# A change to a kernel

A Trainium2 kernel in raw Bass. Each change is traced through the code before it is run; then its result is given, and at the end why.

## The inputs

From the reference program:

~~~python
D_MODEL = 1024
BATCH = 1
SEQ = 4096
DEPTH = 1
DEC_BATCH = 1
DEC_SEQ = 64
PAST_LEN = 4096
CHUNK = 64
RET_HEADS = 4
RET_DK = D_MODEL // 8
RET_DV = D_MODEL // 8
RET_WIDTH = RET_HEADS * RET_DV
ATT_HEAD_DIM = 64
ATT_Q_HEADS = (D_MODEL // 2) // ATT_HEAD_DIM
ATT_KV_HEADS = 2
ATT_GROUP = ATT_Q_HEADS // ATT_KV_HEADS
ATT_WIDTH = ATT_Q_HEADS * ATT_HEAD_DIM
WINDOW = 128
MIX_WIDTH = RET_WIDTH + ATT_WIDTH
IN_WIDTH = (2 * RET_HEADS * RET_DK + RET_HEADS * RET_DV + RET_WIDTH
            + ATT_WIDTH + 2 * ATT_KV_HEADS * ATT_HEAD_DIM + ATT_WIDTH)
ROPE_BASE = 10000.0
NORM_EPS = 1e-6
GN_EPS = 1e-5
kernel_name = "hymba_retention_swa_sink_stream_step"
_drawn_inputs = setup_inputs
def setup_inputs(seed: int = 0) -> dict:
    key = jax.random.key(seed)
    ks = jax.random.split(key, 16)
    f = jnp.float32
    D = D_MODEL
    x_prompt = jax.random.normal(ks[0], (BATCH, SEQ, D), f)
    x_sample = jax.random.normal(ks[1], (DEC_BATCH, DEC_SEQ, D), f)
    c_prompt = jax.random.normal(ks[2], (BATCH, D), f)
    c_sample = jax.random.normal(ks[3], (DEC_BATCH, D), f)
    state_ret = 0.5 * jax.random.normal(ks[4], (DEPTH, DEC_BATCH, RET_HEADS, RET_DK, RET_DV), f)
    cache_k = jax.random.normal(ks[5], (DEPTH, DEC_BATCH, WINDOW, ATT_KV_HEADS, ATT_HEAD_DIM), f)
    cache_v = jax.random.normal(ks[6], (DEPTH, DEC_BATCH, WINDOW, ATT_KV_HEADS, ATT_HEAD_DIM), f)
    norm_g = 1.0 + 0.02 * jax.random.normal(ks[7], (DEPTH, D), f)
    w_ada = 0.5 * jax.random.normal(ks[8], (DEPTH, D, 3 * D), f) * D ** -0.5
    b_ada = 0.01 * jax.random.normal(ks[9], (DEPTH, 3 * D), f)
    w_in = jax.random.normal(ks[10], (DEPTH, D, IN_WIDTH), f) * D ** -0.5
    sink = 0.5 * jax.random.normal(ks[11], (DEPTH, ATT_Q_HEADS), f)
    w_out = jax.random.normal(ks[12], (DEPTH, MIX_WIDTH, D), f) * MIX_WIDTH ** -0.5
    final_g = 1.0 + 0.02 * jax.random.normal(ks[13], (D,), f)
    return {"x_prompt": x_prompt, "x_sample": x_sample, "c_prompt": c_prompt, "c_sample": c_sample,
            "state_ret": state_ret, "cache_k": cache_k, "cache_v": cache_v,
            "norm_g": norm_g, "w_ada": w_ada, "b_ada": b_ada, "w_in": w_in, "sink": sink,
            "w_out": w_out, "final_g": final_g}
def setup_inputs(seed=0):
    import zlib
    import numpy as np
    out = dict(_drawn_inputs(seed))
    spreads = {}
    factors = {'sink': 38.765, 'final_g': 7.524}
    for name, (base, spread) in spreads.items():
        noise = np.random.default_rng([zlib.crc32(name.encode()), seed]).standard_normal(out[name].shape)
        drawn = base * np.exp(spread * noise) if base else spread * noise
        out[name] = __import__('jax').numpy.asarray(drawn.astype(out[name].dtype))
    for name, factor in factors.items():
        out[name] = (out[name] * factor).astype(out[name].dtype)
    return out
~~~

## The kernel

This version passes the check below. Parts that the changes do not touch are left out, as marked.

~~~python
from contextlib import ExitStack
import concourse.bass as bass
from concourse import mybir
F32 = mybir.dt.float32
F32R = mybir.dt.float32r
ALU = mybir.AluOpType
ACT = mybir.ActivationFunctionType
P = 128
D = 1024
KC = D // P
SEQ = 4096
NT = SEQ // P
SAMPLE = NT
HALF = P // 2
COLS = 512
RH = 4
DK = 128
HD = 64
QH = 8
IN_W = 3328
OFF_RQ, OFF_RK, OFF_RV, OFF_RG, OFF_AQ, OFF_KV, OFF_AG = 0, 512, 1024, 1536, 2048, 2560, 2816
KV = 256
NORM_EPS = 1e-6
GN_EPS = 1e-5
GAMMA = [1.0 - 2.0 ** (-5 - h) for h in range(RH)]
SCORE_SCALE = HD ** -0.5
MASKED = -1e30
def build_program(nc, x_prompt, x_sample, c_prompt, c_sample, state_ret, cache_k, cache_v, norm_g, w_ada,
# ... lines 29 to 32 left out
    with ctx:
        def sb(name, shape, dt=F32, where=ctx):
            return where.enter_context(nc.sbuf_tensor(name, shape, dt))
        def sem(name):
            return ctx.enter_context(nc.semaphore(name))
# ... lines 38 to 40 left out
        hh0 = sb("hh0", [P, KC, P], F32R)
        hl0 = sb("hl0", [P, KC, P], F32R)
        xt0 = sb("xt0", [P, D])
        ident = sb("ident", [P, P])
# ... lines 45 to 55 left out
        phase_a = ExitStack()
        stage23 = sb("stage23", [P, 2, 2048], F32, phase_a)
        stage01 = sb("stage01", [P, 2, 2048], F32, phase_a)
# ... lines 59 to 71 left out
        state_s = sb("state_s", [P, COLS], F32, phase_a)
        r_gate = sb("r_gate", [P, COLS], F32, phase_a)
        r_out = sb("r_out", [P, COLS], F32, phase_a)
        yr_t = sb("yr_t", [P, COLS], F32, phase_a)
        decay = sb("decay", [P, COLS], F32, phase_a)
        qdec = sb("qdec", [P, COLS], F32, phase_a)
        tiny_a = sb("tiny_a", [P, 176], F32, phase_a)
# ... lines 79 to 86 left out
        h_scale = tiny_a[:, 108:124].rearrange("p (k c) -> p k c", c=2)
        h_shift = tiny_a[:, 124:140].rearrange("p (k c) -> p k c", c=2)
        mod_rows = s_t
        c_wide = yr_t[:, 0:KC * 32].rearrange("p (k c) -> p k c", k=KC)
        bias_rows = sb("bias_rows", [P, COLS], F32, phase_a)
        phase_a.close()
        wkvh = sb("wkvh", [P, KC, KV], F32R)
        wkvl = sb("wkvl", [P, KC, KV], F32R)
        p_t = sb("p_t", [P, 2, 4, P])
        s_row = sb("s_row", [P, 4, 2 * P])
        o_part = sb("o_part", [P, COLS])
        gate_t = sb("gate_t", [P, COLS])
        ya_f = sb("ya_f", [P, COLS])
        o_part1 = sb("o_part1", [P, COLS])
        out_gate = sb("out_gate", [P, D])
        xt1 = sb("xt1", [P, D])
        yr_in = sb("yr_in", [P, 4, P])
        yh = sb("yh", [P, KC, P], F32R)
        yl = sb("yl", [P, KC, P], F32R)
        aq_row = sb("aq_row", [P, QH, 2, HD], F32R)
        kv_rows = [sb(f"kv_row{u}", [P, 3 * P]) for u in range(2)]
        v_prev = sb("v_prev", [P, P])
# ... lines 109 to 111 left out
        a_gates = [sb(f"a_gate{u}", [P, COLS]) for u in range(2)]
# ... lines 113 to 127 left out
        bank = [ctx.enter_context(nc.psum_tensor(f"bank{i}", [P, COLS], F32)) for i in range(8)]
        za0, za1, xb0, xb1, qs_b, ky_b, out_b, upd_b = bank
        zb0, zb1, zb2, s0_b, s1_b, t0_b, t1_b, pv_b = bank
# ... lines 131 to 135 left out
        w_hi_done, w_lo_done, gate_rows, gate_stored, b_rows_loaded = (
            sem(n) for n in ("w_hi_done", "w_lo_done", "gate_rows", "gate_stored", "b_rows_loaded"))
        x_loaded, rope_loaded, h_stored, yr_stored = (sem(n) for n in ("x_loaded", "rope_loaded", "h_stored", "yr_stored"))
        ssq_done, rstd_mean, rstd_done, xn_done, x_transposed, h_done, hi_done, lo_done = (
            sem(n) for n in ("ssq_done", "rstd_mean", "rstd_done", "xn_done", "x_transposed", "h_done", "hi_done", "lo_done"))
        za_ready = sem("za_ready")
        zq_read, q_done, q_transposed, qt_done, zk_read, k_done, k_transposed, kt_done = (
            sem(n) for n in ("zq_read", "q_done", "q_transposed", "qt_done", "zk_read", "k_done", "k_transposed", "kt_done"))
        q_mul, k_mul = sem("q_mul"), sem("k_mul")
        vdec_done, v_done, rg_tanh, rg_done, s_ready, st_done, out_ready, upd_ready, state_done = (
            sem(n) for n in ("vdec_done", "v_done", "rg_tanh", "rg_done", "s_ready", "st_done", "out_ready",
                             "upd_ready", "state_done"))
        gn_stat_done, gn_mv_done, gn_var_done, gn_rstd_done, gn_done, yr_done, yr_transposed, yrt_done = (
            sem(n) for n in ("gn_stat_done", "gn_mv_done", "gn_var_done", "gn_rstd_done", "gn_done", "yr_done",
                             "yr_transposed", "yrt_done"))
        state_out, wide_set, h_first = sem("state_out"), sem("wide_set"), sem("h_first")
        fixed_loaded, hb_loaded, yr_loaded, cache_loaded, newer_loaded, kv_out = (
            sem(n) for n in ("fixed_loaded", "hb_loaded", "yr_loaded", "cache_loaded", "newer_loaded", "kv_out"))
        xb_loaded = [sem(f"xb{u}_loaded") for u in range(2)]
        y_stored = [sem(f"y{u}_stored") for u in range(2)]
        b_set, b_split, bh_hi, zb_ready = (sem(n) for n in ("b_set", "b_split", "bh_hi", "zb_ready"))
# ... lines 157 to 162 left out
        ag_tanh, ag_done, den_done, rden_done, gate_scaled, gate_turned, ya_done, ya_hi, ya_lo = (
            sem(n) for n in ("ag_tanh", "ag_done", "den_done", "rden_done", "gate_scaled", "gate_turned", "ya_done",
                             "ya_hi", "ya_lo"))
        gate_out = sem("gate_out")
        yr_hi, yr_split, yr_used, o0_ready, o1_ready, o0_read, o1_read, x0_added, x1_added = (
            sem(n) for n in ("yr_hi", "yr_split", "yr_used", "o0_ready", "o1_ready", "o0_read", "o1_read", "x0_added",
                             "x1_added"))
# ... lines 170 to 172 left out
        def wait(eng, s, value):
            if not (isinstance(value, int) and value <= 0):
                eng.wait_ge(s, value)
        def phase_a_over(eng):
            eng.wait_ge(yr_done, SAMPLE + 1)
            eng.wait_ge(yr_stored, 16 * (SAMPLE + 1))
            eng.wait_ge(state_out, 32)
        def heads(ap, n=RH):
            return ap.rearrange("p (h d) -> p h d", h=n)
        w_in_k = w_in.rearrange("(k p) n -> p k n", p=P)
# ... lines 183 to 189 left out
        N_EARLY = len(pieces)
# ... lines 191 to 203 left out
        split_no = {n: i for i, n in enumerate(split_pieces)}
        ada_no = {n: i for i, n in enumerate(n for n, p in enumerate(pieces) if p[0] in ("ada", "gate"))}
        def stage_view(n):
            ap = stages[slot_of[n]]
            if pieces[n][0] == "ada":
                return ap
            width = {"w": COLS, "gate": D, "kv": KV}[pieces[n][0]]
            return ap.rearrange("p (k n) -> p k n", n=width)
        def wait_piece_used(eng, n):
            if n in split_no:
                eng.wait_ge(w_lo_done, split_no[n] + 1)
            else:
                eng.wait_ge(ada_used, ada_no[n] + 1)
        def load_piece(eng, n):
            before = [m for m in range(n) if slot_of[m] == slot_of[n]]
            if before:
                wait_piece_used(eng, before[-1])
            if isinstance(pieces[n][1], list):
                for g, src in enumerate(pieces[n][1]):
                    eng.dma_start(stage_view(n)[g * HD:(g + 1) * HD], src).then_inc(stage_loaded[slot_of[n]], 16)
            else:
                eng.dma_start(stage_view(n), pieces[n][1]).then_inc(stage_loaded[slot_of[n]], 16)
        def arrived(eng, n):
            eng.wait_ge(stage_loaded[slot_of[n]], 16 * turn_of[n])
        def part_of(n, low):
            if pieces[n][0] == "kv":
                return (wkvl if low else wkvh)[:, :, :]
            g, k = pieces[n][2:]
            return (wl if low else wh)[:, g, k:k + 4, :]
        def free_of_phase_a(eng, n):
            if n > N_EARLY:
                eng.wait_ge(za_ready, 4 * SAMPLE + pieces[n][2] + 1)
        def split_hi(act, n):
            arrived(act, n)
            free_of_phase_a(act, n)
            nc.scalar.activation(part_of(n, False), stage_view(n), ACT.Copy).then_inc(w_hi_done, 1)
        def split_lo(dve, n):
            dve.wait_ge(w_hi_done, split_no[n] + 1)
            nc.vector.tensor_tensor(part_of(n, True), stage_view(n), part_of(n, False).bitcast(F32),
                                    ALU.subtract).then_inc(w_lo_done, 1)
        FIRST_W, FIRST_GATE = KC, KC + 8
        B_KV, B_Q, B_GATE, B_OUT, B_OUT_LATE = N_EARLY, N_EARLY + 1, N_EARLY + 3, N_EARLY + 5, N_EARLY + 7
        def phase_tiles(eng, slot, last):
            slot(0, 0)
            slot(0, 1)
            with eng.Fori(1, NT // 2 - 1) as i:
                slot(i, 0)
                slot(i, 1)
            for t in range(NT - 2, last + 1):
                slot(t // 2, t % 2)
        def key_rows(rows, e):
            return rows[:, 0:2 * P].rearrange("p (g e d) -> p g e d", g=2, e=2)[:, :, e, :]
        def cached(rows, half, newer):
            at = slice(HALF * half, HALF * (half + 1))
            of = slice(HALF * newer, HALF * (newer + 1))
            keys = cache_k[of, :].rearrange("p (g d) -> p g d", g=2)
            return [(key_rows(rows, e)[at], keys) for e in range(2)] + [(rows[at, 2 * P:3 * P], cache_v[of, :])]
        def by_pairs(ap):
            return ap.rearrange("p (g j d) -> p j g d", g=2, j=4)
        def static(i):
            return isinstance(i, int)
        @block.sync
        def _(sp):
# ... lines 267 to 291 left out
            def slot(i, u):
# ... lines 293 to 312 left out
                    sp.wait_ge(b_split, 1)
                    sp.dma_start(hf[:, :, :].rearrange("p k r -> p (k r)"), h_dram[1]).then_inc(hb_loaded, 16)
                if not static(i) or t >= 1:
                    wait(sp, yrt_done, t)
                    sp.dma_start(yr_dram[t - 1], yr_t[:, :]).then_inc(yr_stored, 16)
                if static(i) and t == 0:
                    for n in range(FIRST_GATE, N_EARLY):
                        load_piece(sp, n)
# ... lines 321 to 335 left out
                    sp.dma_start(ret_prompt.rearrange("h k v -> k h v"), heads(state[:, :])).then_inc(state_out, 16)
                    for n in range(B_OUT, B_OUT_LATE):
                        load_piece(sp, n)
            phase_tiles(sp, slot, SAMPLE + 1)
            sp.wait_ge(state_done, NT + 1)
            sp.dma_start(ret_sample.rearrange("h k v -> k h v"), heads(state_s[:, :])).then_inc(state_out, 16)
            for n in range(B_OUT_LATE, len(pieces)):
                load_piece(sp, n)
            phase_a_over(sp)
            sp.wait_ge(gate_stored, 32)
            sp.dma_start(yr_in[:, :, :].rearrange("p k r -> p (k r)"), yr_dram[0]).then_inc(yr_loaded, 16)
            sp.dma_start(mask[:, :, :], mask_tab).then_inc(fixed_loaded, 16)
            with nc.allow_non_contiguous_dma(reason="eight sinks, in the heads' order of the pairs"):
                for g in range(2):
# ... lines 350 to 353 left out
            def slot_b(i, u):
# ... lines 355 to 364 left out
                    sp.dma_start(out_gate[:, :], gate_dram[1:2, :].partition_broadcast(P)).then_inc(fixed_loaded, 16)
                if front:
                    if not (static(i) and t == 0):
                        wait(sp, yr_split, t)
                        sp.dma_start(yr_in[:, :, :].rearrange("p k r -> p (k r)"), yr_dram[t]).then_inc(yr_loaded, 16)
                    wait(sp, y_stored[u], 16 * i)
                    if static(i) and t == SAMPLE:
                        wait(sp, pv_ready, 2 * (t - 1))
# ... lines 373 to 397 left out
            sp.wait_ge(state_out, 32)
        @block.gpsimd
        def _(pool):
            nc.gpsimd.memset(c_wide, 0.0).then_inc(wide_set, 1)
            nc.gpsimd.memset(neg_half, -0.5)
            nc.gpsimd.memset(norm_eps, NORM_EPS)
            nc.gpsimd.memset(gn_eps, GN_EPS)
            nc.gpsimd.memset(zero, 0.0).then_inc(const_set, 1)
            nc.gpsimd.memset(state[:, :], 0.0).then_inc(const_set, 1)
            def prep(i, u):
                t = 2 * i + u
                wait(pool, ssq_done, t + 1)
                nc.gpsimd.tensor_tensor(meansq, ssq[:, 0:1], norm_eps, ALU.add).then_inc(rstd_mean, 1)
                wait(pool, rstd_mean, t + 1)
                wait(pool, xn_done, t)
                nc.gpsimd.tensor_tensor(rstd, meansq, neg_half[:, 0:1], ALU.pow).then_inc(rstd_done, 1)
            def slot(i, u):
                t = 2 * i + u
                if not static(i) or t + 1 <= SAMPLE:
                    prep(i + (u + 1) // 2, (u + 1) % 2)
                if not static(i) or t >= 1:
                    wait(pool, gn_mv_done, t)
                    wait(pool, gn_done, t - 1)
                    nc.gpsimd.tensor_tensor(gn_var, gn_mv[:, :, 1], gn_eps, ALU.add).then_inc(gn_var_done, 1)
                    wait(pool, gn_var_done, t)
                    nc.gpsimd.tensor_tensor(gn_rstd, gn_var, neg_half[:, 0:4], ALU.pow).then_inc(gn_rstd_done, 1)
                if static(i) and t == NT - 2:
                    pool.wait_ge(xn_done, NT)
                    nc.gpsimd.memset(xt0[0:HALF, :], 0.0).then_inc(b_set, 1)
            pool.wait_ge(const_set, 2)
            prep(0, 0)
# ... lines 429 to 467 left out
        def _(act):
            act.wait_ge(c_loaded, 48)
            nc.scalar.activation(c_th, c_in, ACT.Tanh, scale=0.5).then_inc(c_tanh, 1)
            def square(i, u):
                t = 2 * i + u
                wait(act, x_loaded, 16 * (t + 1))
                wait(act, x_transposed, t)
                wait(act, rstd_mean, t)
                nc.scalar.activation(xn[:, :], xt0[:, :], ACT.Square, scale=D ** -0.5, accum_out=ssq[:, 0:1]).then_inc(ssq_done, 1)
# ... lines 477 to 490 left out
            def slot(i, u):
# ... lines 492 to 504 left out
                if front:
                    wait(act, vdec_done, t + 1)
                    wait(act, out_ready, t)
                    nc.scalar.activation(v_row[:, :], za0[:, :], ACT.Copy).then_inc(v_done, 1)
                if static(i) and t == SAMPLE + 1:
                    for n in range(B_OUT, B_OUT_LATE):
                        split_hi(act, n)
                if back:
                    wait(act, yr_transposed, t)
                    wait(act, yr_stored, 16 * (t - 1))
                    nc.scalar.activation(yr_t[:, :], ky_b[:, :], ACT.Copy).then_inc(yrt_done, 1)
                if front:
                    wait(act, k_transposed, t + 1)
                    wait(act, s_ready, t)
                    nc.scalar.activation(k_t[:, :], ky_b[:, :], ACT.Copy).then_inc(kt_done, 1)
                    wait(act, za_ready, 4 * t + 4)
                    wait(act, yr_done, t)
                    nc.scalar.activation(r_gate[:, :], za1[:, :], ACT.Tanh, scale=0.5).then_inc(rg_tanh, 1)
                if static(i) and t == NT - 2:
# ... lines 524 to 532 left out
            def softmax(i, u, half):
                t = 2 * i + u
                n = 2 * t + half + 1
                wait(act, bias_done, n)
                for j in range(4):
                    h = 4 * half + j
                    nc.scalar.activation(s_row[:, j, :], s_row[:, j, :], ACT.Exp, bias=s_bias[:, h:h + 1],
                                         scale=SCORE_SCALE, accum_out=row_sum[:, h:h + 1])
                wait(act, sarg_done, n)
                nc.scalar.activation(sink_exp[:, 4 * half:4 * half + 4], sink_arg[:, 4 * half:4 * half + 4],
                                     ACT.Exp).then_inc(exp_done, 1)
            def p_out(i, u, half):
                t = 2 * i + u
                wait(act, p_transposed, 2 * t + half + 1)
                wait(act, pv_ready, 2 * t + half)
                nc.scalar.activation(p_t[:, 0].rearrange("p b r -> p (b r)"), t0_b[:, :], ACT.Copy).then_inc(pt0_done, 1)
            def slot_b(i, u):
                t = 2 * i + u
# ... lines 551 to 553 left out
                if front:
                    wait(act, zb_ready, 3 * t + 1)
                    wait(act, pv_ready, 2 * (t - 1))
                    wait(act, v_shifted, t - 1)
                    lo = HALF if static(i) and t == SAMPLE else 0
                    keys = zb0[lo:P, 0:P].rearrange("p (g d) -> p g d", g=2).unsqueeze(2).to_broadcast([P - lo, 2, 2, HD])
                    nc.scalar.activation(kv_rows[u][lo:P, 0:2 * P].rearrange("p (g e d) -> p g e d", g=2, e=2), keys, ACT.Copy)
                    nc.scalar.activation(kv_rows[u][lo:P, 2 * P:3 * P], zb0[lo:P, P:2 * P], ACT.Copy).then_inc(kv_done, 1)
                if back:
                    softmax(*prev, 0)
                if front:
                    wait(act, zb_ready, 3 * t + 2)
                    wait(act, qk_transposed, t)
                    wait(act, aqt_done, t)
                    nc.scalar.activation(aq_row[:, :, 0, :].rearrange("p (j g) d -> p j g d", g=2), by_pairs(zb1[:, :]),
                                         ACT.Copy).then_inc(aq_hi, 1)
                if back:
                    p_out(*prev, 0)
                    softmax(*prev, 1)
                if front:
                    wait(act, zb_ready, 3 * t + 3)
                    wait(act, gate_turned, t - 1)
                    nc.scalar.activation(a_gates[u][:, :].rearrange("p (j g d) -> p j g d", j=4, g=2), by_pairs(zb2[:, :]),
                                         ACT.Tanh, scale=0.5).then_inc(ag_tanh, 1)
                if static(i) and t == 0:
                    split_hi(act, B_OUT_LATE)
                if back:
                    p_out(*prev, 1)
                    wait(act, gate_turned, t)
                    wait(act, ya_done, t - 1)
                    nc.scalar.activation(gate_t[:, :], s0_b[:, :], ACT.Copy).then_inc(gate_out, 1)
                    wait(act, ya_done, t)
                    wait(act, o1_ready, t - 1)
                    nc.scalar.activation(yh[:, 4:8, :].rearrange("p k r -> p (k r)"), ya_f[:, :], ACT.Copy).then_inc(ya_hi, 1)
                if front:
                    wait(act, qk_transposed, t + 1)
# ... lines 590 to 598 left out
                    nc.scalar.activation(ak_h[:, :, P:2 * P], s1_b[:, 0:2 * P].rearrange("p (g r) -> p g r", g=2),
                                         ACT.Copy).then_inc(ak_hi, 1)
                if static(i) and t == 0:
                    split_hi(act, B_OUT_LATE + 1)
                if back:
# ... lines 604 to 606 left out
                    wait(act, fsum_done, t - 1)
                    nc.scalar.activation(zb2[:, :], xr[:, 0:COLS], ACT.Square, scale=D ** -0.5, accum_out=ssq[:, 0:1]).then_inc(fsq0_done, 1)
                    wait(act, x1_added, t)
                    wait(act, fsq0_done, t)
                    nc.scalar.activation(zb2[:, :], xr[:, COLS:D], ACT.Square, scale=D ** -0.5, accum_out=ssq[:, 1:2]).then_inc(fsq_done, 1)
            phase_tiles(act, slot_b, SAMPLE + 1)
        @block.vector
        def _(dve):
            V = nc.vector
# ... lines 616 to 623 left out
            def normalise(i, u):
                t = 2 * i + u
                wait(dve, rstd_done, t + 1)
                V.tensor_scalar(xn[:, :], xt0[:, :], rstd, None, ALU.mult).then_inc(xn_done, 1)
            def split_h(i, u):
                t = 2 * i + u
                wait(dve, h_done, t + 1)
                wait(dve, za_ready, 4 * (t - 1))
                V.tensor_copy(hhs[u][:, :, :], hf[:, :, :]).then_inc(hi_done, 1)
                wait(dve, hi_done, t + 1)
                V.tensor_tensor(hls[u][:, :, :], hf[:, :, :], hhs[u][:, :, :].bitcast(F32), ALU.subtract).then_inc(lo_done, 1)
            def split_hb(i, u):
                t = 2 * i + u
                wait(dve, hb_loaded, 16 * (t + 1))
                if static(i) and t == 0:
                    dve.wait_ge(za_ready, 4 * (SAMPLE + 1))
                wait(dve, zb_ready, 3 * t)
                V.tensor_copy(hh0[:, :, :], hf[:, :, :]).then_inc(bh_hi, 1)
                wait(dve, bh_hi, t + 1)
                V.tensor_tensor(hl0[:, :, :], hf[:, :, :], hh0[:, :, :].bitcast(F32), ALU.subtract).then_inc(b_split, 1)
            def rotate(t, z, row, zread, mul, done):
                z4 = z[:, :].rearrange("p (h e d) -> p h e d", h=RH, e=2)
                sin = rope[:, 64:192].rearrange("p (e d) -> p e d", e=2).unsqueeze(1).to_broadcast([P, RH, 2, 64])
                cos = rope[:, 0:64].unsqueeze(1).to_broadcast([P, 2 * RH, 64])
                V.tensor_tensor(swap[:, :].rearrange("p (h e d) -> p h e d", h=RH, e=2), z4[:, :, ::-1, :], sin,
                                ALU.mult).then_inc(mul, 1)
                V.tensor_tensor(heads(row[:, :], 8), heads(z[:, :], 8), cos, ALU.mult).then_inc(zread, 1)
                wait(dve, mul, t + 1)
                wait(dve, zread, t + 1)
                V.tensor_tensor(row[:, :], row[:, :], swap[:, :], ALU.add).then_inc(done, 1)
            def slot(i, u):
# ... lines 655 to 675 left out
                if back:
                    wait(dve, out_ready, t)
                    wait(dve, gn_mv_done, t - 1)
                    for h in range(RH):
                        last = V.bn_stats(gn_stats[:, h, :], out_b[:, h * DK:(h + 1) * DK])
                    last.then_inc(gn_stat_done, 1)
                    wait(dve, gn_stat_done, t)
                    wait(dve, gn_var_done, t - 1)
                    wait(dve, upd_ready, t)
                    st = state_s if static(i) and t - 1 == SAMPLE else state
# ... lines 686 to 689 left out
                    for h in range(RH):
                        last = V.bn_aggr(gn_mv[:, h, :], gn_stats[:, h, :])
                    last.then_inc(gn_mv_done, 1)
                    wait(dve, gn_rstd_done, t)
                    wait(dve, yr_transposed, t - 1)
                    for h in range(RH):
                        cols = slice(h * DK, (h + 1) * DK)
                        last = V.tensor_scalar(r_out[:, cols], out_b[:, cols], gn_mv[:, h, 0:1], gn_rstd[:, h:h + 1],
                                               ALU.subtract, ALU.mult)
                    last.then_inc(gn_done, 1)
                    wait(dve, gn_done, t)
                    wait(dve, rg_done, t)
                    V.scalar_tensor_tensor(r_out[:, :], r_out[:, :], 0.5, r_gate[:, :], ALU.mult, ALU.mult).then_inc(yr_done, 1)
                if more and not (static(i) and t == 0):
                    split_h(*nxt)
                if front:
# ... lines 706 to 712 left out
                    wait(dve, out_ready, t)
                    V.tensor_tensor(q_t[:, :], qs_b[:, :], qdec[:, :], ALU.mult).then_inc(qt_done, 1)
                if static(i) and t == 0:
                    split_h(*nxt)
# ... lines 717 to 792 left out
            def p_out(i, u, half):
                t = 2 * i + u
                wait(dve, p_transposed, 2 * t + half + 1)
                wait(dve, pv_ready, 2 * t + half)
                V.tensor_copy(p_t[:, 1].rearrange("p b r -> p (b r)"), t1_b[:, :]).then_inc(pt1_done, 1)
            def final(i, u):
                t = 2 * i + u
                wait(dve, frstd_done, t + 1)
                V.scalar_tensor_tensor(xts[u][:, :], xts[u][:, :], rstd, fin_g[:, :], ALU.mult, ALU.mult).then_inc(fin_done, 1)
            def slot_b(i, u):
# ... lines 803 to 818 left out
                if front:
                    wait(dve, aq_hi, t + 1)
                    V.tensor_tensor(aq_row[:, :, 1, :].rearrange("p (j g) d -> p j g d", g=2), by_pairs(zb1[:, :]),
                                    aq_row[:, :, 0, :].rearrange("p (j g) d -> p j g d", g=2).bitcast(F32),
                                    ALU.subtract).then_inc(aq_lo, 1)
                    wait(dve, ag_tanh, t + 1)
                    for g in range(2):
# ... lines 826 to 828 left out
                if back:
# ... lines 830 to 836 left out
                    V.scalar_tensor_tensor(heads(a_gates[1 - u][:, :], QH), heads(a_gates[1 - u][:, :], QH), 0.5,
                                           rden.unsqueeze(2).to_broadcast([P, QH, HD]), ALU.mult,
                                           ALU.mult).then_inc(gate_scaled, 1)
                    p_out(*prev, 1)
                if not static(i) or t + 1 <= SAMPLE:
                    split_hb(*nxt)
                if back:
                    wait(dve, pv_ready, 2 * t)
                    wait(dve, ya_hi, t - 1)
                    wait(dve, ya_lo, t - 1)
                    wait(dve, gate_out, t)
                    V.tensor_tensor(ya_f[:, :], pv_b[:, :], gate_t[:, :], ALU.mult).then_inc(ya_done, 1)
                    wait(dve, ya_hi, t)
                    wait(dve, ya_done, t)
                    V.tensor_tensor(yl[:, 4:8, :].rearrange("p k r -> p (k r)"), ya_f[:, :],
                                    yh[:, 4:8, :].rearrange("p k r -> p (k r)").bitcast(F32), ALU.subtract).then_inc(ya_lo, 1)
                if front:
                    wait(dve, ak_hi, t + 1)
# ... lines 855 to 858 left out
                    V.tensor_tensor(ak_l[:, :, P:2 * P], s1_b[:, 0:2 * P].rearrange("p (g r) -> p g r", g=2),
                                    ak_h[:, :, P:2 * P].bitcast(F32), ALU.subtract).then_inc(ak_lo, 1)
                if static(i) and t == 0:
                    for n in range(B_OUT_LATE, len(pieces)):
                        split_lo(dve, n)
                if front:
                    wait(dve, yr_loaded, 16 * (t + 1))
                    wait(dve, yr_used, t)
                    V.tensor_copy(yh[:, 0:4, :], yr_in[:, :, :]).then_inc(yr_hi, 1)
                    wait(dve, yr_hi, t + 1)
                    V.tensor_tensor(yl[:, 0:4, :], yr_in[:, :, :], yh[:, 0:4, :].bitcast(F32), ALU.subtract).then_inc(yr_split, 1)
                if back:
                    if static(i) and t == SAMPLE + 1:
                        dve.wait_ge(fixed_loaded, 96)
                    xr = xts[1 - u]
                    wait(dve, o0_ready, t)
                    wait(dve, x0_added, t - 1)
                    V.tensor_tensor(o_part[:, :], zb0[:, :], out_gate[:, 0:COLS], ALU.mult).then_inc(o0_read, 1)
                    wait(dve, xb_loaded[1 - u], 16 * (i + u))
                    wait(dve, o0_read, t)
                    V.tensor_tensor(xr[:, 0:COLS], xr[:, 0:COLS], o_part[:, :], ALU.add).then_inc(x0_added, 1)
                    wait(dve, o1_ready, t)
                    wait(dve, x1_added, t - 1)
                    V.tensor_tensor(o_part1[:, :], zb1[:, :], out_gate[:, COLS:D], ALU.mult).then_inc(o1_read, 1)
                    wait(dve, o1_read, t)
                    V.tensor_tensor(xr[:, COLS:D], xr[:, COLS:D], o_part1[:, :], ALU.add).then_inc(x1_added, 1)
            phase_tiles(dve, slot_b, SAMPLE + 2)
        @block.tensor
        def _(pe):
            mm = nc.tensor.matmul
            def dense(out, xh, xl, weights, part=(0, 1, 2), chunks=range(KC), first=True, last=True):
                w_hi, w_lo = weights
                passes = [(xh, w_hi), (xh, w_lo), (xl, w_hi)]
                for n in part:
                    a, b = passes[n]
                    for k in chunks:
                        ins = mm(out, a[:, k, :], b[:, k, :], start=first and n == part[0] and k == chunks[0],
                                 stop=last and n == part[-1] and k == chunks[-1])
                return ins
            def group(g):
                return wh[:, g], wl[:, g]
            def transpose_x(i, u):
                t = 2 * i + u
                wait(pe, xn_done, t + 1)
                wait(pe, h_done, t)
                if static(i) and t == 1:
                    pe.wait_ge(h_first, 1)
                for k in range(KC):
                    last = nc.tensor.transpose((xb0 if k < 4 else xb1)[:, (k % 4) * P:(k % 4 + 1) * P],
                                               xn[:, k * P:(k + 1) * P], ident[:, :])
                last.then_inc(x_transposed, 1)
# ... lines 910 to 922 left out
            def dense_first(out, g):
                pe.wait_ge(w_hi_done, 2 * g + 2)
                if g == 0:
                    pe.wait_ge(hi_done, 1)
                dense(out, hh0, hl0, group(g), part=(0,), last=False)
                pe.wait_ge(lo_done, 1)
                dense(out, hh0, hl0, group(g), part=(2,), first=False, last=False)
                pe.wait_ge(w_lo_done, 2 * g + 2)
                return dense(out, hh0, hl0, group(g), part=(1,), first=False)
            def dense_kv(i, u):
                t = 2 * i + u
                wait(pe, b_split, t + 1)
                wait(pe, o0_read, t - 1)
                if static(i) and t == 0:
                    pe.wait_ge(w_lo_done, split_no[B_KV] + 1)
                    pe.wait_ge(v_done, SAMPLE + 1)
                dense(zb0[:, 0:KV], hh0, hl0, (wkvh, wkvl)).then_inc(zb_ready, 1)
            def slot(i, u):
# ... lines 941 to 945 left out
                if front:
                    if first:
                        dense_first(za0[:, :], 0).then_inc(za_ready, 1)
                    else:
                        wait(pe, lo_done, t + 1)
                        wait(pe, v_done, t)
                        dense(za0[:, :], h_hi, h_lo, group(0)).then_inc(za_ready, 1)
                if back:
                    wait(pe, st_done, t)
                    wait(pe, state_done, t - 1)
                    wait(pe, gn_done, t - 1)
                    wait(pe, v_done, t)
                    st = state_s if static(i) and t - 1 == SAMPLE else state
# ... lines 959 to 967 left out
                if static(i) and t == SAMPLE + 1:
                    dense_kv(0, 0)
                    pe.wait_ge(w_lo_done, split_no[B_GATE - 1] + 1)
                    pe.wait_ge(rg_done, SAMPLE + 1)
                    dense(zb1[:, :], hh0, hl0, group(0), part=(0, 1), last=False)
                if not static(i) or t + 1 <= SAMPLE:
                    transpose_x(i + (u + 1) // 2, (u + 1) % 2)
                if front:
# ... lines 976 to 978 left out
                    else:
                        dense(za1[:, :], h_hi, h_lo, group(1)).then_inc(za_ready, 1)
                    wait(pe, q_done, t + 1)
                    wait(pe, st_done, t)
# ... lines 983 to 988 left out
                        dense_first(za0[:, :], 2).then_inc(za_ready, 1)
                    else:
                        dense(za0[:, :], h_hi, h_lo, group(2)).then_inc(za_ready, 1)
                if back:
                    wait(pe, yr_done, t)
                    wait(pe, kt_done, t)
                    for h in range(RH):
                        c = slice(h * DK, (h + 1) * DK)
                        last = nc.tensor.transpose(ky_b[:, c], r_out[:, c], ident[:, :])
                    last.then_inc(yr_transposed, 1)
                if static(i) and t == SAMPLE + 1:
                    dense(zb1[:, :], hh0, hl0, group(0), part=(2,), first=False).then_inc(zb_ready, 1)
                    pe.wait_ge(w_lo_done, split_no[B_OUT - 1] + 1)
                    dense(zb2[:, :], hh0, hl0, group(1)).then_inc(zb_ready, 1)
                if front:
                    wait(pe, zk_read, t + 1)
                    if static(i) and t == 0:
                        pe.wait_ge(w_lo_done, 8)
                    dense(za1[:, :], h_hi, h_lo, group(3), part=(0, 1), last=False)
                    wait(pe, k_done, t + 1)
                    wait(pe, yrt_done, t)
                    for h in range(RH):
                        c = slice(h * DK, (h + 1) * DK)
                        last = nc.tensor.transpose(ky_b[:, c], k_row[:, c], ident[:, :])
                    last.then_inc(k_transposed, 1)
                    dense(za1[:, :], h_hi, h_lo, group(3), part=(2,), first=False).then_inc(za_ready, 1)
                    wait(pe, qt_done, t + 1)
                    wait(pe, kt_done, t + 1)
                    for h in range(RH):
                        c = slice(h * DK, (h + 1) * DK)
# ... lines 1019 to 1049 left out
            def turn_p(i, u, half):
                t = 2 * i + u
                wait(pe, exp_done, 2 * t + half + 1)
                wait(pe, pt0_done, 2 * t + half)
                wait(pe, pt1_done, 2 * t + half)
                for j in range(4):
                    at = 2 * (j % 2) + j // 2
                    for s in range(2):
                        last = nc.tensor.transpose((t0_b, t1_b)[s][:, at * P:(at + 1) * P],
                                                   s_row[:, j, s * P:(s + 1) * P], ident[:, :])
                last.then_inc(p_transposed, 1)
# ... lines 1061 to 1079 left out
                def retention_out_0():
                    wait(pe, yr_split, t)
                    wait(pe, kv_done, t + 1 if front else t)
                    if static(i) and t == 1:
                        pe.wait_ge(w_lo_done, len(split_pieces))
                    dense(zb0[:, :], yh, yl, group(2), chunks=range(4), last=False)
                def retention_out_1(part=(0, 1, 2)):
                    wait(pe, aq_lo, t + 1 if front else t)
                    ins = dense(zb1[:, :], yh, yl, group(3), part=part, chunks=range(4), first=part[0] == 0, last=False)
                    if part[-1] == 2:
                        ins.then_inc(yr_used, 1)
# ... lines 1091 to 1175 left out
_OUTS = [("y_prompt", (SEQ, D), (1, SEQ, D)), ("y_sample", (HALF, D), (1, HALF, D)),
# ... lines 1177 to 1179 left out
_SHAPES = {"x_prompt": (SEQ, D), "x_sample": (HALF, D), "c_prompt": (1, D), "c_sample": (1, D),
           "state_ret": (RH, DK, DK), "cache_k": (P, P), "cache_v": (P, P), "norm_g": (1, D), "w_ada": (D, 3 * D),
           "b_ada": (1, 3 * D), "w_in": (D, IN_W), "sink": (1, QH), "w_out": (D, D), "final_g": (1, D)}
def kernel(**inputs):
# ... lines 1184 to 1190 left out
    for name, a in given.items():
        arrays["in_" + name] = a
        args.append(nc.dram_tensor("in_" + name, a.shape, F32, kind="ExternalInput").ap())
    for i, (name, shape, _) in enumerate(_OUTS):
        args.append(nc.dram_tensor(f"out_{i}", shape, F32, kind="ExternalOutput").ap())
    args.append(nc.dram_tensor("h_scratch", (NT + 1, P, D), F32, kind="Internal").ap())
    args.append(nc.dram_tensor("yr_scratch", (NT + 1, P, COLS), F32, kind="Internal").ap())
    args.append(nc.dram_tensor("gate_scratch", (2, D), F32, kind="Internal").ap())
# ... lines 1199 to 1202 left out
~~~

## The check

Each version is built for the chip and then run in the instruction-level simulator with its race detector on. The run must end, and the outputs must be finite and agree with the reference within bounds. A version can fail by a data race, a semaphore race, a deadlock, NaN or inf, wrong values, a read of memory that it has not written, or a refusal by the build. The simulator fills memory that was never written with NaN and refuses most reads of bytes that still belong to an earlier tile.

## Change 1, to the kernel above

~~~diff
--- before.py
+++ after.py
@@ -72,7 +72,7 @@
         state_s = sb("state_s", [P, COLS], F32, phase_a)
         r_gate = sb("r_gate", [P, COLS], F32, phase_a)
         r_out = sb("r_out", [P, COLS], F32, phase_a)
-        yr_t = sb("yr_t", [P, COLS], F32, phase_a)
+        c_wide = sb("c_wide", [P, KC, 32], F32, phase_a)
         decay = sb("decay", [P, COLS], F32, phase_a)
         qdec = sb("qdec", [P, COLS], F32, phase_a)
         tiny_a = sb("tiny_a", [P, 176], F32, phase_a)
@@ -87,7 +87,6 @@
         h_scale = tiny_a[:, 108:124].rearrange("p (k c) -> p k c", c=2)
         h_shift = tiny_a[:, 124:140].rearrange("p (k c) -> p k c", c=2)
         mod_rows = s_t
-        c_wide = yr_t[:, 0:KC * 32].rearrange("p (k c) -> p k c", k=KC)
         bias_rows = sb("bias_rows", [P, COLS], F32, phase_a)
         phase_a.close()
         wkvh = sb("wkvh", [P, KC, KV], F32R)
@@ -95,14 +94,14 @@
         p_t = sb("p_t", [P, 2, 4, P])
         s_row = sb("s_row", [P, 4, 2 * P])
         o_part = sb("o_part", [P, COLS])
-        gate_t = sb("gate_t", [P, COLS])
         ya_f = sb("ya_f", [P, COLS])
         o_part1 = sb("o_part1", [P, COLS])
+        yl = sb("yl", [P, KC, P], F32R)
         out_gate = sb("out_gate", [P, D])
         xt1 = sb("xt1", [P, D])
-        yr_in = sb("yr_in", [P, 4, P])
+        yr_in = sb("yr_in", [P, 4, 4, 32])
+        yr_f = sb("yr_f", [P, 4, P])
         yh = sb("yh", [P, KC, P], F32R)
-        yl = sb("yl", [P, KC, P], F32R)
         aq_row = sb("aq_row", [P, QH, 2, HD], F32R)
         kv_rows = [sb(f"kv_row{u}", [P, 3 * P]) for u in range(2)]
         v_prev = sb("v_prev", [P, P])
@@ -145,9 +144,8 @@
         vdec_done, v_done, rg_tanh, rg_done, s_ready, st_done, out_ready, upd_ready, state_done = (
             sem(n) for n in ("vdec_done", "v_done", "rg_tanh", "rg_done", "s_ready", "st_done", "out_ready",
                              "upd_ready", "state_done"))
-        gn_stat_done, gn_mv_done, gn_var_done, gn_rstd_done, gn_done, yr_done, yr_transposed, yrt_done = (
-            sem(n) for n in ("gn_stat_done", "gn_mv_done", "gn_var_done", "gn_rstd_done", "gn_done", "yr_done",
-                             "yr_transposed", "yrt_done"))
+        gn_stat_done, gn_mv_done, gn_var_done, gn_rstd_done, gn_done, yr_done = (
+            sem(n) for n in ("gn_stat_done", "gn_mv_done", "gn_var_done", "gn_rstd_done", "gn_done", "yr_done"))
         state_out, wide_set, h_first = sem("state_out"), sem("wide_set"), sem("h_first")
         fixed_loaded, hb_loaded, yr_loaded, cache_loaded, newer_loaded, kv_out = (
             sem(n) for n in ("fixed_loaded", "hb_loaded", "yr_loaded", "cache_loaded", "newer_loaded", "kv_out"))
@@ -163,7 +161,7 @@
         ag_tanh, ag_done, den_done, rden_done, gate_scaled, gate_turned, ya_done, ya_hi, ya_lo = (
             sem(n) for n in ("ag_tanh", "ag_done", "den_done", "rden_done", "gate_scaled", "gate_turned", "ya_done",
                              "ya_hi", "ya_lo"))
-        gate_out = sem("gate_out")
+        gate_out, yr_turned = sem("gate_out"), sem("yr_turned")
         yr_hi, yr_split, yr_used, o0_ready, o1_ready, o0_read, o1_read, x0_added, x1_added = (
             sem(n) for n in ("yr_hi", "yr_split", "yr_used", "o0_ready", "o1_ready", "o0_read", "o1_read", "x0_added",
                              "x1_added"))
@@ -313,8 +311,8 @@
                     sp.wait_ge(b_split, 1)
                     sp.dma_start(hf[:, :, :].rearrange("p k r -> p (k r)"), h_dram[1]).then_inc(hb_loaded, 16)
                 if not static(i) or t >= 1:
-                    wait(sp, yrt_done, t)
-                    sp.dma_start(yr_dram[t - 1], yr_t[:, :]).then_inc(yr_stored, 16)
+                    wait(sp, yr_done, t)
+                    sp.dma_start(yr_dram[t - 1], r_out[:, :]).then_inc(yr_stored, 16)
                 if static(i) and t == 0:
                     for n in range(FIRST_GATE, N_EARLY):
                         load_piece(sp, n)
@@ -336,6 +334,11 @@
                     sp.dma_start(ret_prompt.rearrange("h k v -> k h v"), heads(state[:, :])).then_inc(state_out, 16)
                     for n in range(B_OUT, B_OUT_LATE):
                         load_piece(sp, n)
+            def load_yr(t):
+                for j in range(4):
+                    sp.dma_start(yr_in[32 * j:32 * (j + 1), :, :, :],
+                                 yr_dram[t].rearrange("(i r) (k j c) -> r k i j c", r=32, k=4, j=4)[:, :, :, j, :]
+                                 ).then_inc(yr_loaded, 16)
             phase_tiles(sp, slot, SAMPLE + 1)
             sp.wait_ge(state_done, NT + 1)
             sp.dma_start(ret_sample.rearrange("h k v -> k h v"), heads(state_s[:, :])).then_inc(state_out, 16)
@@ -343,7 +346,7 @@
                 load_piece(sp, n)
             phase_a_over(sp)
             sp.wait_ge(gate_stored, 32)
-            sp.dma_start(yr_in[:, :, :].rearrange("p k r -> p (k r)"), yr_dram[0]).then_inc(yr_loaded, 16)
+            load_yr(0)
             sp.dma_start(mask[:, :, :], mask_tab).then_inc(fixed_loaded, 16)
             with nc.allow_non_contiguous_dma(reason="eight sinks, in the heads' order of the pairs"):
                 for g in range(2):
@@ -365,8 +368,8 @@
                     sp.dma_start(out_gate[:, :], gate_dram[1:2, :].partition_broadcast(P)).then_inc(fixed_loaded, 16)
                 if front:
                     if not (static(i) and t == 0):
-                        wait(sp, yr_split, t)
-                        sp.dma_start(yr_in[:, :, :].rearrange("p k r -> p (k r)"), yr_dram[t]).then_inc(yr_loaded, 16)
+                        wait(sp, yr_turned, t)
+                        load_yr(t)
                     wait(sp, y_stored[u], 16 * i)
                     if static(i) and t == SAMPLE:
                         wait(sp, pv_ready, 2 * (t - 1))
@@ -398,7 +401,7 @@
             sp.wait_ge(state_out, 32)
         @block.gpsimd
         def _(pool):
-            nc.gpsimd.memset(c_wide, 0.0).then_inc(wide_set, 1)
+            nc.gpsimd.memset(c_wide[:, :, :], 0.0).then_inc(wide_set, 1)
             nc.gpsimd.memset(neg_half, -0.5)
             nc.gpsimd.memset(norm_eps, NORM_EPS)
             nc.gpsimd.memset(gn_eps, GN_EPS)
@@ -509,10 +512,6 @@
                 if static(i) and t == SAMPLE + 1:
                     for n in range(B_OUT, B_OUT_LATE):
                         split_hi(act, n)
-                if back:
-                    wait(act, yr_transposed, t)
-                    wait(act, yr_stored, 16 * (t - 1))
-                    nc.scalar.activation(yr_t[:, :], ky_b[:, :], ACT.Copy).then_inc(yrt_done, 1)
                 if front:
                     wait(act, k_transposed, t + 1)
                     wait(act, s_ready, t)
@@ -572,7 +571,7 @@
                     softmax(*prev, 1)
                 if front:
                     wait(act, zb_ready, 3 * t + 3)
-                    wait(act, gate_turned, t - 1)
+                    wait(act, ya_done, t - 1)
                     nc.scalar.activation(a_gates[u][:, :].rearrange("p (j g d) -> p j g d", j=4, g=2), by_pairs(zb2[:, :]),
                                          ACT.Tanh, scale=0.5).then_inc(ag_tanh, 1)
                 if static(i) and t == 0:
@@ -580,8 +579,7 @@
                 if back:
                     p_out(*prev, 1)
                     wait(act, gate_turned, t)
-                    wait(act, ya_done, t - 1)
-                    nc.scalar.activation(gate_t[:, :], s0_b[:, :], ACT.Copy).then_inc(gate_out, 1)
+                    nc.scalar.activation(a_gates[1 - u][:, :], s0_b[:, :], ACT.Copy).then_inc(gate_out, 1)
                     wait(act, ya_done, t)
                     wait(act, o1_ready, t - 1)
                     nc.scalar.activation(yh[:, 4:8, :].rearrange("p k r -> p (k r)"), ya_f[:, :], ACT.Copy).then_inc(ya_hi, 1)
@@ -691,7 +689,7 @@
                         last = V.bn_aggr(gn_mv[:, h, :], gn_stats[:, h, :])
                     last.then_inc(gn_mv_done, 1)
                     wait(dve, gn_rstd_done, t)
-                    wait(dve, yr_transposed, t - 1)
+                    wait(dve, yr_stored, 16 * (t - 1))
                     for h in range(RH):
                         cols = slice(h * DK, (h + 1) * DK)
                         last = V.tensor_scalar(r_out[:, cols], out_b[:, cols], gn_mv[:, h, 0:1], gn_rstd[:, h:h + 1],
@@ -845,7 +843,7 @@
                     wait(dve, ya_hi, t - 1)
                     wait(dve, ya_lo, t - 1)
                     wait(dve, gate_out, t)
-                    V.tensor_tensor(ya_f[:, :], pv_b[:, :], gate_t[:, :], ALU.mult).then_inc(ya_done, 1)
+                    V.tensor_tensor(ya_f[:, :], pv_b[:, :], a_gates[1 - u][:, :], ALU.mult).then_inc(ya_done, 1)
                     wait(dve, ya_hi, t)
                     wait(dve, ya_done, t)
                     V.tensor_tensor(yl[:, 4:8, :].rearrange("p k r -> p (k r)"), ya_f[:, :],
@@ -862,11 +860,15 @@
                     for n in range(B_OUT_LATE, len(pieces)):
                         split_lo(dve, n)
                 if front:
-                    wait(dve, yr_loaded, 16 * (t + 1))
+                    wait(dve, yr_loaded, 4 * 16 * (t + 1))
+                    wait(dve, yr_split, t)
+                    V.transpose(yr_f[:, :, :].rearrange("p k r -> p (k r)"),
+                                yr_in[:, :, :, :].rearrange("p k i c -> p (k i c)")).then_inc(yr_turned, 1)
+                    wait(dve, yr_turned, t + 1)
                     wait(dve, yr_used, t)
-                    V.tensor_copy(yh[:, 0:4, :], yr_in[:, :, :]).then_inc(yr_hi, 1)
+                    V.tensor_copy(yh[:, 0:4, :], yr_f[:, :, :]).then_inc(yr_hi, 1)
                     wait(dve, yr_hi, t + 1)
-                    V.tensor_tensor(yl[:, 0:4, :], yr_in[:, :, :], yh[:, 0:4, :].bitcast(F32), ALU.subtract).then_inc(yr_split, 1)
+                    V.tensor_tensor(yl[:, 0:4, :], yr_f[:, :, :], yh[:, 0:4, :].bitcast(F32), ALU.subtract).then_inc(yr_split, 1)
                 if back:
                     if static(i) and t == SAMPLE + 1:
                         dve.wait_ge(fixed_loaded, 96)
@@ -969,7 +971,9 @@
                     dense_kv(0, 0)
                     pe.wait_ge(w_lo_done, split_no[B_GATE - 1] + 1)
                     pe.wait_ge(rg_done, SAMPLE + 1)
-                    dense(zb1[:, :], hh0, hl0, group(0), part=(0, 1), last=False)
+                    dense(zb1[:, :], hh0, hl0, group(0)).then_inc(zb_ready, 1)
+                    pe.wait_ge(w_lo_done, split_no[B_OUT - 1] + 1)
+                    dense(zb2[:, :], hh0, hl0, group(1)).then_inc(zb_ready, 1)
                 if not static(i) or t + 1 <= SAMPLE:
                     transpose_x(i + (u + 1) // 2, (u + 1) % 2)
                 if front:
@@ -989,24 +993,13 @@
                         dense_first(za0[:, :], 2).then_inc(za_ready, 1)
                     else:
                         dense(za0[:, :], h_hi, h_lo, group(2)).then_inc(za_ready, 1)
-                if back:
-                    wait(pe, yr_done, t)
-                    wait(pe, kt_done, t)
-                    for h in range(RH):
-                        c = slice(h * DK, (h + 1) * DK)
-                        last = nc.tensor.transpose(ky_b[:, c], r_out[:, c], ident[:, :])
-                    last.then_inc(yr_transposed, 1)
-                if static(i) and t == SAMPLE + 1:
-                    dense(zb1[:, :], hh0, hl0, group(0), part=(2,), first=False).then_inc(zb_ready, 1)
-                    pe.wait_ge(w_lo_done, split_no[B_OUT - 1] + 1)
-                    dense(zb2[:, :], hh0, hl0, group(1)).then_inc(zb_ready, 1)
                 if front:
                     wait(pe, zk_read, t + 1)
                     if static(i) and t == 0:
                         pe.wait_ge(w_lo_done, 8)
                     dense(za1[:, :], h_hi, h_lo, group(3), part=(0, 1), last=False)
                     wait(pe, k_done, t + 1)
-                    wait(pe, yrt_done, t)
+                    wait(pe, kt_done, t)
                     for h in range(RH):
                         c = slice(h * DK, (h + 1) * DK)
                         last = nc.tensor.transpose(ky_b[:, c], k_row[:, c], ident[:, :])
~~~

### Trace

1. The diff, in order:
- `yr_t` leaves phase A. `c_wide` becomes its own 1 KiB tensor there.
- `gate_t` goes, `yl` moves up, `yr_in` is reshaped to [P,4,4,32], and `yr_f` is new.
- `yr_transposed` and `yrt_done` go. `yr_turned` is new.
- SP stores `r_out` instead of `yr_t`, on `yr_done`.
- `load_yr` issues four DMAs into `yr_in`, paced by `yr_turned`.
- The pool memset takes `c_wide[:, :, :]`.
- ACT loses the `ky_b` to `yr_t` copy, and its tanh waits on `ya_done, t - 1`. The turned gate goes into `a_gates[1 - u]`.
- DVE waits on `yr_stored` before writing `r_out`, reads `a_gates[1 - u]` for `ya_f`, and adds `V.transpose` to `yr_f`.
- PE merges the `zb1` and `zb2` dense passes, drops the yr transposes, and its k transposes wait on `kt_done`.

2. Space. Phase A shrinks by 1 KiB (2 KiB `yr_t` to 1 KiB `c_wide`). Phase B loses `gate_t` (2 KiB) and gains `yr_f` (2 KiB), so the net is zero. Neither peak grows.

3. Overlays. Counting from the start of `wkvh`, the old order put `gate_t` at 26..28 KiB, `out_gate` at 32..36, `xt1` at 36..40, `yr_in` at 40..42, `yh` at 42..46 and `yl` at 46..50. The new order has `ya_f` 26..28, `o_part1` 28..30, `yl` 30..34, `out_gate` 34..38, `xt1` 38..42, `yr_in` 42..44, `yr_f` 44..46 and `yh` 46..50. From `aq_row` at 50 the offsets are unchanged.
Does a moved buffer get written while phase A still uses the bytes? SP writes `yr_in` and the later loads after `phase_a_over(sp)`, which waits for `yr_done`, all 33 stores and `state_out`. The DVE writes of `yr_f`, `yh[:, 0:4]` and `yl[:, 0:4]` follow `yr_loaded`, hence the same point. The upper halves of `yh` and `yl` follow `ya_done` in trip 1. These moved writes close. ACT's early writes, such as `kv_rows`, stay at their offset, but `decay`, `qdec`, `tiny_a` and `bias_rows` slide down 1 KiB. ACT's call of the guard would stand in lines left out, so that point is unseen.

4. `c_wide`. The pool clears all [P,8,32] elements before `wide_set`, the signal used before. The users are in left-out lines. The new bytes no longer double as `yr_t`, so the old reuse hazard disappears.

5. The store of `r_out`. DVE makes it in place: gn writes, waits for `gn_done, t`, then multiplies and increments `yr_done`. In slot t SP does `wait(sp, yr_done, t)` and stores into `yr_dram[t - 1]`. In slot 1 the value is 1 and the target is 0. In slot 33 the value is 33 and the target 32, the last of NT+1 = 33 rows. Can the next gn write overtake the store's read? In slot t DVE waits for `yr_stored` at 16*(t-1). In slot 2 that is 16, store 0 complete; in slot 33 it is 512, 32 stores complete. Each store is issued only after the following overwrite was allowed, so the full count identifies it. The Trainium skill's DMA page says only the full count of 16 means landed, and that is what is used.

6. Does that new wait close a cycle? DVE slot t needs SP slot t-1's store, which needs `yr_done, t-1` from DVE slot t-1. `sp.wait_ge(b_split, 1)` stands just before the store, under a condition in a left-out line of slot. If it belongs to slot 33, the store DVE awaits there is SP slot 32's, which is already past. The condition is unseen, so a cycle is not shown.

7. `ky_b` on PE. Trip t's k transposes now wait for `kt_done` at t, ACT's `k_t` copy of the previous tile. In trip 0 nothing is pending; in trip 16 the count is 16; in trip 32 it is 32. The bank has no other phase A reader left in the printed lines. The removed `yr_done` wait carried `gn_done` too, but the next output write has its own `wait(pe, gn_done, t - 1)`. ACT's overwrite of `r_gate` still has `wait(act, yr_done, t)`. Both closed.

8. Merged dense at trip 33. `zb1` is bank 1 (`za1`); `rg_done, SAMPLE + 1` precedes it. `zb2` is bank 2 (`xb0`), whose last x transposes belong to tile 32. Its h was read before `h_done`, which precedes the splits that dense on tile 32 needed. The wait `split_no[B_OUT - 1] + 1` comes earlier in PE's order; the output matmuls in the preceding back block have been issued and need nothing later from PE. The zb_ready order remains 1, 2, 3. No chain back to a later PE instruction appears.

9. The layout. Source `(i r) (k j c) -> r k i j c` has i = 4 and c = 32. The DMA for j puts Y[32i+r, 128k+32j+c] at partition 32j+r, position (k,i,c). The skill's VectorE page says DVE transposes 32×32 blocks independently. Block (j; k,i) swaps r and c, leaving partition 32j+c, column k*128+32i+r. That is Y[token 32i+r, feature 128k+32j+c], which the old PE transpose gave at row d, column k*128+token. Sample: token 37, feature 200 is i=1, r=5, k=1, j=2, c=8; it goes to partition 72, k=1, column 37, and 200-128 = 72. Correct. The destination steps partitions in dim 0 only, runs are 128 contiguous bytes, and both operands of the transpose are SBUF float32 with equal start quadrants.

10. `yr_loaded`. Four DMAs give 64 per tile; DVE waits for 64*(t+1): 64, 1088 at t=16, 2112 at t=32. Could a later tile's increments fill an earlier count? `load_yr(t)` waits for `yr_turned, t`, which follows the previous full 64, so no. The four destinations are disjoint 32-partition bands and cover all 128. `yr_in` is therefore free and fully written when transposed.

11. `yr_f`. The transpose waits for `yr_split, t`, the last reader of the previous tile, itself behind `yr_hi`. The copy waits for `yr_turned, t + 1` and `yr_used, t`; the subtraction waits for `yr_hi, t + 1`. Every same-engine dependency has a semaphore.

12. `a_gates`. In trip t ACT writes `a_gates[1 - u]` after `gate_turned, t`, so PE has read it, and that follows `gate_scaled`. DVE reads it after `gate_out, t`. The tanh write of `a_gates[u]` replaces tile t-2, consumed in trip t-1 as `ya_done` number t-1, the value waited for. At t=2 this is 1; at t=32 it is 31. ACT already awaited that count in trip t-1, so no stall cycle arises.

13. Forecast. No fault is found in the printed lines. The riskiest new access is DVE rewriting `r_out` beside the store DMA, closed by `wait(dve, yr_stored, 16 * (t - 1))`. What remains is the unseen `b_split` condition and the builder's view of the four-dimensional source. The expectation is a pass.

Verdict before the run: it passes the check (chance of passing: 78 in 100).

### Result

The version passed the check.

## Why change 1 passed

A near version failed with a data race:

~~~text
RaceCondition: Single-core race (core 0)
WRITE(out_gate) without proper synchronization with prior op READ(stage01) which is Activation instruction #415, but this WRITE is only synchronized with Activation instructions through #410. The current op is SDMA packets on HWDGE queue of SP (qSPDynamicHW) engines 0,1,2,3,4,5,6,7,8,9,10,11,12,13,14,15 (#187 on engine 0).
Prior Instruction I-885 : ACT Activation wait:S[za_ready]>=132 out=[dt.float32r@wh_set+12288:[[16384, 128], [1, 2048]]] in=[dt.float32@stage01_set+2048:[[4096, 128], [1, 2048]], 0, 1, 0] func=ActivationFunctionType.Copy  update:S[w_hi_done]++1
[cut]
~~~

From that version to this one:

~~~diff
--- before.py
+++ after.py
@@ -97,4 +97,5 @@
         ya_f = sb("ya_f", [P, COLS])
         o_part1 = sb("o_part1", [P, COLS])
+        yl = sb("yl", [P, KC, P], F32R)
         out_gate = sb("out_gate", [P, D])
         xt1 = sb("xt1", [P, D])
@@ -102,5 +103,4 @@
         yr_f = sb("yr_f", [P, 4, P])
         yh = sb("yh", [P, KC, P], F32R)
-        yl = sb("yl", [P, KC, P], F32R)
         aq_row = sb("aq_row", [P, QH, 2, HD], F32R)
         kv_rows = [sb(f"kv_row{u}", [P, 3 * P]) for u in range(2)]
~~~

The risk is the stacked layout. Counted from the common base, `stage23` covers 0..16 KiB and `stage01` 16..32 KiB. In phase B, `wkvh` through `o_part` fill 0..26 KiB. The kernel before the change put `gate_t`, `ya_f` and `o_part1` next, so `out_gate` began at 32, just past `stage01`. Removing `gate_t` alone would pull it to 30..34.

That is the near version. Its message names the pair: the SP queue's write of `out_gate` against ACT's read of `stage01_set+2048`, which is 24..32 KiB. They overlap in 30..32. `phase_a_over` waits for `yr_done`, `yr_stored` and `state_out`; none counts reads of the stage buffers, and the message says the write was ordered only through ACT instruction #410, not #415.

Placing `yl` (4 KiB) before `out_gate` puts `yl` at 30..34 and the DMA target at 34..38. `yl[:, 0:4]` takes the shared 2 KiB. DVE writes it after the `split_lo` loop at t == 0, and `split_lo` has `dve.wait_ge(w_hi_done, split_no[n] + 1)`, incremented by ACT's reads of the stage. `yl[:, 4:8]` lies past 32.

The deciding rule, that overlaid bytes need their last reader ordered before the new writer, comes from the code and the message.

On a chip. No chip run of this version is shown, and a pass in the simulator leaves that open.

The trace in hindsight. The forecast was right, but the layout was closed by a wrong cause. Step 3 says the moved writes "follow `yr_loaded`, hence the same point" and "These moved writes close". That point, `phase_a_over`, does not wait for ACT's reads of `stage01`; `yl[:, 0:4]` is safe through `w_hi_done` in `split_lo`. Step 3 computed 30..34 and 34..38 correctly, yet never placed `stage01` at 16..32.

Step 5's "issued only after the following overwrite was allowed" is false: the overwrite of slot t+1 waits for the store of slot t at 16*t.

Step 6 and part of step 3 rested on left-out lines. The run settles the `b_split` doubt, the four-dimensional source and the block transpose assumed in step 9, in the simulator only.

To carry over. When a buffer is removed from a stack that overlays an earlier phase, recompute which old buffer lies under each moved one, and check that the new writer waits for that buffer's last reader; a guard for the phase may not cover staging buffers still in use.
